# A change to a kernel

A Trainium2 kernel in Tile. Each change is traced through the code before it is run; then its result is given, and at the end why.

## The reference

~~~python
import jax, jax.numpy as jnp
from jax import lax
import numpy as np
D_MODEL = 2048
BATCH = 1
SEQ = 512
DEPTH = 1
CHUNK = 64
N_META = 16
HEAD_DIM = 128
D_ATTN = D_MODEL // 2
ATTN_HEADS = D_ATTN // HEAD_DIM
POOL_WINDOWS = (2, 4, 8, 16)
N_POOL_GROUPS = len(POOL_WINDOWS)
D_POOL = D_MODEL // 2
POOL_GROUP_DIM = D_POOL // N_POOL_GROUPS
D_FF = 11 * D_MODEL // 4
CONV_WIDTH = 3
Q_BLOCK = 128
EPS = 1e-6
SPLIT_SIZES = (D_ATTN, D_ATTN, D_ATTN, ATTN_HEADS, D_POOL, D_MODEL, D_MODEL)
SPLIT_IDX = tuple(int(i) for i in np.cumsum(SPLIT_SIZES)[:-1])
D_IN = sum(SPLIT_SIZES)
F_OFF = 3 * D_ATTN
kernel_name = 'hybrid_fox_pool_convffn'
def rmsnorm(x, g):
    xf = x.astype(jnp.float32)
    y = xf * lax.rsqrt(jnp.mean(xf * xf, axis=-1, keepdims=True) + EPS)
    return (y * g.astype(jnp.float32)).astype(x.dtype)
def forgetting_attention(q, k, v, logf):
    B, L, H, Dh = q.shape
    n_blocks = -(-L // Q_BLOCK)
    Lp = n_blocks * Q_BLOCK
    pad = ((0, 0), (0, Lp - L), (0, 0), (0, 0))
    q = jnp.pad(q, pad)
    k = jnp.pad(k, pad)
    v = jnp.pad(v, pad)
    logf = jnp.pad(logf, ((0, 0), (0, Lp - L), (0, 0)))
    c = jnp.cumsum(logf, axis=1)
    c = jnp.transpose(c, (0, 2, 1))
    scale = HEAD_DIM ** -0.5
    pos = jnp.arange(Lp)
    outs = []
    for i in range(n_blocks):
        q0, q1 = i * Q_BLOCK, (i + 1) * Q_BLOCK
        qb = q[:, q0:q1]
        kb = k[:, :q1]
        vb = v[:, :q1]
        s = jnp.einsum('bqhd,bkhd->bhqk', qb, kb).astype(jnp.float32) * scale
        bias = c[:, :, q0:q1, None] - c[:, :, None, :q1]
        mask = pos[q0:q1, None] >= pos[None, :q1]
        s = jnp.where(mask[None, None], s + bias, -jnp.inf)
        p = jax.nn.softmax(s, axis=-1).astype(vb.dtype)
        outs.append(jnp.einsum('bhqk,bkhd->bqhd', p, vb))
    o = jnp.concatenate(outs, axis=1)[:, :L]
    return o.reshape(B, L, H * Dh)
def multiscale_pool(u, pool_w, pool_scale):
    B, L, _ = u.shape
    uf = u.astype(jnp.float32).reshape(B, L, N_POOL_GROUPS, POOL_GROUP_DIM)
    csum = jnp.cumsum(uf, axis=1)
    pos = jnp.arange(L)
    outs = []
    for g, w in enumerate(POOL_WINDOWS):
        cg = csum[:, :, g]
        prev = jnp.pad(cg[:, :L - w], ((0, 0), (w, 0), (0, 0)))
        cnt = jnp.minimum(pos + 1, w).astype(jnp.float32)[None, :, None]
        outs.append((cg - prev) / cnt - uf[:, :, g])
    d = jnp.stack(outs, axis=2).astype(u.dtype)
    y = jnp.einsum('blgc,gcd->blgd', d, pool_w).reshape(B, L, D_POOL)
    return y * pool_scale
def mixer_block(h, w_in, b_in, w_attn_o, pool_w, pool_scale, w_pool_o, w_out):
    B, L, _ = h.shape
    z = h @ w_in + b_in
    q, k, v, f_logit, u, g_attn, g_pool = jnp.split(z, SPLIT_IDX, axis=-1)
    q = q.reshape(B, L, ATTN_HEADS, HEAD_DIM)
    k = k.reshape(B, L, ATTN_HEADS, HEAD_DIM)
    v = v.reshape(B, L, ATTN_HEADS, HEAD_DIM)
    logf = jax.nn.log_sigmoid(f_logit.astype(jnp.float32))
    attn = forgetting_attention(q, k, v, logf)
    pool = multiscale_pool(u, pool_w, pool_scale)
    m = jax.nn.sigmoid(g_attn) * (attn @ w_attn_o) + jax.nn.sigmoid(g_pool) * (pool @ w_pool_o)
    return m @ w_out
def causal_dwconv(a, conv_w, conv_b):
    L = a.shape[1]
    ap = jnp.pad(a, ((0, 0), (CONV_WIDTH - 1, 0), (0, 0)))
    out = conv_b
    for j in range(CONV_WIDTH):
        out = out + ap[:, j:j + L] * conv_w[j]
    return out
def conv_ffn(h, w_up, conv_w, conv_b, w_down):
    a = causal_dwconv(h @ w_up, conv_w, conv_b)
    gate, val = jnp.split(a, 2, axis=-1)
    return (jax.nn.gelu(gate, approximate=True) * val) @ w_down
def setup_inputs(seed: int = 0) -> dict:
    key = jax.random.key(seed)
    ks = jax.random.split(key, 18)
    f32 = jnp.float32
    nrm = lambda k, shape, s: jax.random.normal(k, shape, f32) * s
    gain = lambda k, n: jnp.ones((DEPTH, n), f32) + nrm(k, (DEPTH, n), 0.02)
    b_in = nrm(ks[4], (DEPTH, D_IN), 0.02)
    f_bias = jax.random.uniform(ks[5], (DEPTH, ATTN_HEADS), f32, 1.0, 5.0)
    b_in = b_in.at[:, F_OFF:F_OFF + ATTN_HEADS].add(f_bias)
    return {
        'x': nrm(ks[0], (BATCH, SEQ, D_MODEL), 1.0),
        'meta_tokens': nrm(ks[1], (N_META, D_MODEL), 1.0),
        'mix_pre_g': gain(ks[2], D_MODEL),
        'w_in': nrm(ks[3], (DEPTH, D_MODEL, D_IN), D_MODEL ** -0.5),
        'b_in': b_in,
        'w_attn_o': nrm(ks[6], (DEPTH, D_ATTN, D_MODEL), D_ATTN ** -0.5),
        'pool_w': nrm(ks[7], (DEPTH, N_POOL_GROUPS, POOL_GROUP_DIM, POOL_GROUP_DIM), POOL_GROUP_DIM ** -0.5),
        'pool_scale': jnp.ones((DEPTH, D_POOL), f32) + nrm(ks[8], (DEPTH, D_POOL), 0.1),
        'w_pool_o': nrm(ks[9], (DEPTH, D_POOL, D_MODEL), D_POOL ** -0.5),
        'w_out': nrm(ks[10], (DEPTH, D_MODEL, D_MODEL), D_MODEL ** -0.5),
        'mix_post_g': gain(ks[11], D_MODEL),
        'ffn_pre_g': gain(ks[12], D_MODEL),
        'w_ffn_up': nrm(ks[13], (DEPTH, D_MODEL, 2 * D_FF), D_MODEL ** -0.5),
        'ffn_conv_w': nrm(ks[14], (DEPTH, CONV_WIDTH, 2 * D_FF), CONV_WIDTH ** -0.5),
        'ffn_conv_b': nrm(ks[15], (DEPTH, 2 * D_FF), 0.02),
        'w_ffn_down': nrm(ks[16], (DEPTH, D_FF, D_MODEL), D_FF ** -0.5),
        'ffn_post_g': gain(ks[17], D_MODEL),
    }
def reference(x, meta_tokens, mix_pre_g, w_in, b_in, w_attn_o, pool_w, pool_scale, w_pool_o,
              w_out, mix_post_g, ffn_pre_g, w_ffn_up, ffn_conv_w, ffn_conv_b, w_ffn_down,
              ffn_post_g):
    B = x.shape[0]
    meta = jnp.broadcast_to(meta_tokens.astype(x.dtype)[None], (B, N_META, D_MODEL))
    r = jnp.concatenate([meta, x], axis=1)
    for l in range(DEPTH):
        h = rmsnorm(r, mix_pre_g[l])
        mix = mixer_block(h, w_in[l], b_in[l], w_attn_o[l], pool_w[l], pool_scale[l],
                          w_pool_o[l], w_out[l])
        r = r + rmsnorm(mix, mix_post_g[l])
        h = rmsnorm(r, ffn_pre_g[l])
        ff = conv_ffn(h, w_ffn_up[l], ffn_conv_w[l], ffn_conv_b[l], w_ffn_down[l])
        r = r + rmsnorm(ff, ffn_post_g[l])
    return r[:, N_META:]
_drawn_inputs = setup_inputs
def setup_inputs(seed=0):
    import zlib
    import numpy as np
    out = dict(_drawn_inputs(seed))
    spreads = {}
    factors = {'mix_pre_g': 2.981,
     'mix_post_g': 3.519,
     'ffn_pre_g': 3.493,
     'ffn_conv_b': 3.475,
     'ffn_post_g': 4.884}
    for name, (base, spread) in spreads.items():
        noise = np.random.default_rng([zlib.crc32(name.encode()), seed]).standard_normal(out[name].shape)
        drawn = base * np.exp(spread * noise) if base else spread * noise
        out[name] = __import__('jax').numpy.asarray(drawn.astype(out[name].dtype))
    for name, factor in factors.items():
        out[name] = (out[name] * factor).astype(out[name].dtype)
    return out
~~~

## The kernel

This version passes the check below. Parts that the changes do not touch are left out, as marked.

~~~python
from contextlib import ExitStack
import concourse.bass as bass
import concourse.tile as tile
from concourse import mybir
from concourse._compat import with_exitstack
F32 = mybir.dt.float32
F32R = mybir.dt.float32r
AF = mybir.ActivationFunctionType
OP = mybir.AluOpType
AX = mybir.AxisListType
PSUM = bass.MemoryType.PSUM
DRAM = bass.MemoryType.DRAM
RAW, HI, LO = 5, 4, 4
P = 128
D = 2048
KT = D // P
META = 16
SEQ = 512
L = META + SEQ
T0 = META - 2
NT = L - T0
NA = 258
NB = 256
HB = T0 + NA
H = 8
DFF = 5632
FT = DFF // P
GRP = 4
NG = FT // GRP
EPS = 1e-6
# ... lines 31 to 33 left out
C_G = [64, 80, 96, 112]
C_W = 128
C_B = C_W + 3 * 88
C_PS = C_B + 88
C_BF = C_PS + 8
C_N = C_BF + 1
def f32(ap):
    return ap.bitcast(F32)
@with_exitstack
def block(ctx, tc, xT, win, wf, wao, wpw, wpo, wout, wup, wdn, consts, out):
    nc = tc.nc
    ctx.enter_context(tc.manual_schedule())
    act, dve, pool, pe = nc.scalar, nc.vector, nc.gpsimd, nc.tensor
    cp = ctx.enter_context(tc.tile_pool(name="const", bufs=1))
    fp = ctx.enter_context(tc.tile_pool(name="act", bufs=70))
    wp = ctx.enter_context(tc.tile_pool(name="wts", bufs=2))
    sp = ctx.enter_context(tc.tile_pool(name="small", bufs=4))
    pp = ctx.enter_context(tc.tile_pool(name="psum", bufs=2, space=PSUM))
    dp = ctx.enter_context(tc.tile_pool(name="dram", bufs=1, space=DRAM))
    def F(name, dt=F32, n=L):
        return fp.tile([P, n], dt, name=name, tag="F")
    def mm_ps(name):
        return pp.tile([P, 1024], F32, name=name, tag="mm", bufs=3)
# ... lines 57 to 63 stand in the diff
    for h in range(H):
        order += [("in", h), ("in", 8 + h), ("in", 16 + h)]
    LAG = 4
    for i in range(16 + LAG):
        if i < 16:
            order.append(("in", 32 + i))
        if i >= LAG and (i - LAG) % 2 == 0:
            order.append(("ao", (i - LAG) // 2))
    order += [("in", 24 + j) for j in range(8)]
    LAG2 = 2
    for i in range(16 + LAG2):
        if i < 16:
            order.append(("in", 48 + i))
        if i == 0:
            order.append(("pw",))
        if i >= LAG2 and (i - LAG2) % 2 == 0:
            order.append(("po", (i - LAG2) // 2))
    order += [("out", i) for i in range(16)] * 2
    ups = lambda g: [("up", s * FT + g * GRP + f) for f in range(GRP) for s in (0, 1)]
# ... lines 83 to 91 left out
    raws, ready = [], []
    at = {"load": 0, "conv": 0, "use": 0}
    NL = 2 * len(order)
    def load_next():
        n = at["load"]
        if n < NL:
            key = order[n // 2]
            raw = wp.tile([P, 1024], F32, name="wraw", tag="wraw", bufs=RAW)
            c = 1024 * (n % 2)
            nc.sync.dma_start(raw, srcs[key[0]](*key[1:])[:, c:c + 1024])
            raws.append(raw)
            at["load"] += 1
    def convert_next(copy=act.copy):
        n = at["conv"]
        if n < NL - 8:
            if n == at["load"]:
                load_next()
            raw = raws[n]
            raws[n] = None
            hi = wp.tile([P, 1024], F32R, name="whi", tag="whi", bufs=HI)
            lo = wp.tile([P, 1024], F32R, name="wlo", tag="wlo", bufs=LO)
            copy(hi, raw)
# ... lines 114 to 137 stand in the diff
            split(raw, hi, lo)
            last_w.append((hi, lo))
            at["quarter"] += 1
            while at["load"] < min(NL, q // 2 + 1 + RAW):
                load_next()
        return last_w[i]
    last_w = []
    class Side:
        def __init__(self):
            self.gens, self.wait = [], 0.0
        def add(self, gen):
            self.gens.append(gen)
        def tick(self, us):
            if self.gens:
                self.wait -= us
            while self.gens and self.wait <= 0:
                try:
                    self.wait += next(self.gens[0])
                except StopIteration:
                    self.gens.pop(0)
        def finish(self):
            while self.gens:
                self.wait = 0.0
                self.tick(0.0)
    side = Side()
    def split(src, hi, lo):
        act.copy(hi, src)
        dve.tensor_tensor(lo, src, f32(hi), op=OP.subtract)
    def mm3(parts, nk, w, x):
        us = sum(3 * (xs.stop - xs.start) / 2330.0 for _, xs in parts)
        for k in range(nk):
            wh, wl = w(k)
            xh, xl = x(k)
            for j, (a, b) in enumerate(((wh, xh), (wh, xl), (wl, xh))):
                for po, xs in parts:
                    pe.matmul(po, a, b[:, xs], start=k == 0 and j == 0, stop=k == nk - 1 and j == 2)
            side.tick(us)
    ones = cp.tile([P, P], F32, name="ones")
# ... lines 176 to 239 stand in the diff
        yield 2.0
        act.activation(fa, fa, AF.Exp, scale=-1.0)
        dve.tensor_scalar(fb, fa, 1.0, None, op0=OP.add)
        act.activation(fc, fb, AF.Ln)
        yield 2.0
        dve.tensor_scalar(fb, fb, -1.0, None, op0=OP.add)
        dve.tensor_tensor(fa, fa, fb, op=OP.subtract)
        dve.tensor_tensor(fc, fc, fa, op=OP.add)
        dve.scalar_tensor_tensor(fx, fx, 0.0, fc, op0=OP.min, op1=OP.subtract)
        yield 2.0
        cur, nxt = fx, fa
        sh = 1
        while sh < L:
            dve.tensor_copy(nxt[:, :sh], cur[:, :sh])
# ... lines 254 to 264 stand in the diff
        dve.tensor_copy(ccol, pc[:, :32].rearrange("p (i h) -> p i h", h=H))
        pc2 = s_ps("pc2")
        pe.transpose(pc2[:2, :H], cur[:, T0:META], ident[:H, :H])
        dve.tensor_copy(ccol2, pc2[:2, :H])
        r["crow"] = crow_load(0)
        yield 3.0
    def proj(name, w, full):
        ps = mm_ps(name)
        parts = FULL if full else TAIL
        mm3([(ps[:, po], xs) for po, xs in parts], KT, w, lambda k: (xh[k], xl[k]))
        return ps[:, 248:776] if full else ps[:, 254:768]
    vmeta = cp.tile([P, H, META], F32, name="vmeta")
    ah, al = [None] * H, [None] * H
    s2 = cp.tile([2, H, META], F32, name="s2")
    def qkv(h):
        r = {}
        if h:
            r["crow"] = crow_load(h)
        def evac(nm, base, full, ps):
            cols = slice(0, L) if full else slice(T0, L)
            b = col(C_BIN + base + h)
            t = F("t_" + nm)
            dve.tensor_tensor(t[:, cols], ps, rstd[:, cols], op=OP.mult)
            if nm == "v":
                act.activation(t, t, AF.Identity, bias=b)
                r["v"] = t
                dve.tensor_copy(vmeta[:, h, :], t[:, :META])
            else:
                hi, lo = F(nm + "h", F32R), F(nm + "l", F32R)
                act.activation(hi[:, cols], t[:, cols], AF.Identity, bias=b)
                dve.scalar_tensor_tensor(lo[:, cols], t[:, cols], b, f32(hi[:, cols]), op0=OP.add, op1=OP.subtract)
# ... lines 296 to 304 stand in the diff
            for e in todo:
                evac(*e)
            todo = []
        return r
    def crow_load(h):
        crow = F("crow")
        nc.gpsimd.dma_start(crow, c_dram[h:h + 1, :].to_broadcast([P, L]))
        return crow
    def normalise(s, st, nk):
        dve.reciprocal(st[:, 3:4], st[:, 2:3])
        dve.tensor_scalar(s[:, :nk], s[:, :nk], st[:, 3:4], None, op0=OP.mult)
    def attention(h, r):
        yield 3.0
        qh, ql = r["q"]
        kh, kl = r["k"]
        vT = r["v"]
        vh, vl = F("vh", F32R, SEQ), F("vl", F32R, SEQ)
        vmh = sp.tile([META, P], F32R, name="vmh", bufs=2)
        vml = sp.tile([META, P], F32R, name="vml", bufs=2)
        pv = s_ps("pv")
        for j in range(4):
            pe.transpose(pv[:, P * j:P * (j + 1)], vT[:, META + P * j:META + P * (j + 1)], ident)
        split(pv, vh, vl)
# ... lines 328 to 339 stand in the diff
            nk = q0 + P
            dd = F("dd")
            act.activation(dd[:, :nk], r["crow"][:, :nk], AF.Identity, scale=-1.0, bias=ccol[:, i, h:h + 1])
            pool.affine_select(dd[:, q0:nk], dd[:, q0:nk], [[-1, P]], OP.is_ge, NEG, base=0, channel_multiplier=1)
            if i < 3:
                ps = s_ps("ps")
                parts = [(ps[:, :max(nk, 256)], slice(0, max(nk, 256)))]
                pss = ps[:, :nk]
            else:
                ps = mm_ps("ps3")
                parts = [(ps[:, po], xs) for po, xs in FULL]
                pss = ps[:, 248:776]
            for j, (a, b) in enumerate(((qh, kh), (qh, kl), (ql, kh))):
                for po, xs in parts:
                    pe.matmul(po, a[:, q0:nk], b[:, xs], start=j == 0, stop=j == 2)
            s = F("s")
            dve.scalar_tensor_tensor(s[:, :nk], pss, SCALE, dd[:, :nk], op0=OP.mult, op1=OP.add)
            st = sp.tile([P, 4], F32, name="st", bufs=6)
            dve.reduce_max(st[:, 0:1], s[:, :nk], axis=AX.X)
# ... lines 359 to 387 stand in the diff
            c = slice(P * j, P * (j + 1))
            steps.append((vh[:, c], vl[:, c], pth[j], ptl[j], min(P * j, 256)))
        for n, (a, b, c, d, q0) in enumerate(steps):
            for j, (u, w) in enumerate(((a, c), (a, d), (b, c))):
                pe.matmul(pa[:, q0:], u, w[:, q0:], start=n == 0 and j == 0, stop=n == 4 and j == 2)
        ah[h], al[h] = F("ah", F32R), F("al", F32R)
        split(pa, ah[h][:, META:], al[h][:, META:])
        yield 0
    def meta_queries():
        d2 = cp.tile([2, H, META], F32, name="d2")
        dve.tensor_tensor(d2, ccol2.unsqueeze(2).to_broadcast([2, H, META]), cmeta, op=OP.subtract)
        dve.scalar_tensor_tensor(s2, s2, SCALE, d2, op0=OP.mult, op1=OP.add)
        pool.affine_select(s2, s2, [[0, H], [-1, META]], OP.is_ge, NEG, base=T0, channel_multiplier=1)
        m2 = cp.tile([2, H], F32, name="m2")
        z2 = cp.tile([2, H], F32, name="z2")
        dve.reduce_max(m2, s2, axis=AX.X)
        dve.tensor_tensor(s2, s2, m2.unsqueeze(2).to_broadcast([2, H, META]), op=OP.subtract)
        act.activation(s2, s2, AF.Exp)
        dve.reduce_sum(z2, s2, axis=AX.X)
        dve.reciprocal(z2, z2)
        dve.tensor_tensor(s2, s2, z2.unsqueeze(2).to_broadcast([2, H, META]), op=OP.mult)
        mask = cp.tile([P, H, 2], F32, name="mask")
        m1 = cp.tile([P, H, 2], F32, name="m1")
# ... lines 411 to 417 stand in the diff
        dve.tensor_tensor(bd, pt[:, :2].unsqueeze(1).to_broadcast([P, H, 2]), mask, op=OP.mult)
        vm = cp.tile([P, P], F32, name="vm")
# ... lines 420 to 426 stand in the diff
            split(pa[:, 2 * h:2 * h + 2], ah[h][:, T0:META], al[h][:, T0:META])
        yield 0
    def last_attention(h, r):
        yield from attention(h, r)
        yield from meta_queries()
    side.add(norm_x())
    for h in range(H):
        r = qkv(h)
        side.add(attention(h, r) if h < H - 1 else last_attention(h, r))
    def gate(name, m):
        return gate_act(proj(name, weights("in", m), False), m)
    def gate_act(ps, m):
        t = F("gt")
        dve.tensor_tensor(t[:, T0:], ps, rstd[:, T0:], op=OP.mult)
        act.activation(t[:, T0:], t[:, T0:], AF.Sigmoid, bias=col(C_BIN + m))
        return t
    def half_proj(name, w, i, xs_h, xs_l):
        ps = mm_ps(name)
        mm3([(ps[:, po], xs) for po, xs in TAIL], 8, lambda k: w(8 * (i % 2) + k), lambda k: (xs_h[k], xs_l[k]))
        return ps[:, 254:768]
    mp, sig = [], {}
# ... lines 448 to 462 left out
    def pool_out(g, w):
        for a in range(2):
            ps = mm_ps("py")
# ... lines 466 to 468 left out
            hi, lo = F("yh", F32R), F("yl", F32R)
# ... lines 470 to 473 left out
    for j in range(8):
        ps = proj("pu", weights("in", 24 + j), True)
        u, d = F("u"), F("d")
        win_ = 2 << (j // 2)
        dve.tensor_tensor(u, ps, rstd, op=OP.mult)
        act.activation(u, u, AF.Identity, bias=col(C_BIN + 24 + j))
        a, sh, v = u, 1, 0
        while sh < win_:
# ... lines 482 to 488 left out
            a, sh = b, sh * 2
        dve.scalar_tensor_tensor(d[:, T0:], a[:, T0:], 1.0 / win_, u[:, T0:], op0=OP.mult, op1=OP.subtract)
        if win_ == 16:
            dve.scalar_tensor_tensor(d[:, T0:T0 + 1], a[:, T0:T0 + 1], 1.0 / (T0 + 1), u[:, T0:T0 + 1],
                                     op0=OP.mult, op1=OP.subtract)
        dh[j], dl[j] = F("dh", F32R), F("dl", F32R)
        split(d[:, T0:], dh[j][:, T0:], dl[j][:, T0:])
    for i in range(16 + LAG2):
        if i < 16:
            ps = proj("pgp", weights("in", 48 + i), False)
            if i == 0:
                w = weights("pw")
                for g in range(4):
                    pool_out(g, w)
            sig[i] = gate_act(ps, 48 + i)
        if i >= LAG2:
            j = i - LAG2
            if j % 2 == 0:
                w = weights("po", j // 2)
            ps = half_proj("ppo", w, j, yh, yl)
            t = sig.pop(j)
            dve.tensor_tensor(t[:, T0:], t[:, T0:], ps, op=OP.mult)
            dve.tensor_tensor(mp[j][:, T0:], mp[j][:, T0:], t[:, T0:], op=OP.add)
    del xh, xl
# ... lines 513 to 522 stand in the diff
    def mixer_out(e):
        o, n, c = HALF[e]
        mix = []
        acc = F("acc2")
        for i in range(KT):
            w = weights("out", i)
            ps = s_ps("pw")
            mm3([(ps[:, :n], slice(c, c + n))], KT, w, lambda k: (mh[k], ml[k]))
            t = F("mix", n=NA)
            act.copy(t[:, :n], ps[:, :n])
            mix.append(t)
            if i == 0:
                act.activation(acc[:, :n], ps[:, :n], AF.Square)
            else:
                sq = F("sq2", n=NA)
                act.activation(sq[:, :n], ps[:, :n], AF.Square)
                dve.tensor_tensor(acc[:, :n], acc[:, :n], sq[:, :n], op=OP.add)
# ... lines 540 to 546 stand in the diff
            if i < KT:
                xs[i] = F("x2", n=NA)
# ... lines 549 to 599 stand in the diff
        ps = s_ps("pu0")
        mm3([(ps[:, :n], slice(0, n))], KT, w,
            lambda k: (hb[e][k][:, :n], hb[e][k][:, NA:NA + n]))
        dve.tensor_tensor(z[:, o:o + n], ps[:, :n], rs2[:, o:o + n], op=OP.mult)
    def up_full(m):
        w = weights("up", m)
        ps = mm_ps("pup")
        for k in range(KT):
            wh, wl = w(k)
            for j in range(3):
                a = (wh, wh, wl)[j]
                b = (0, NA, 0)[j]
                for e, (o, n, c) in enumerate(HALF):
                    pe.matmul(ps[:, 254 + o:254 + o + n], a, hb[e][k][:, b:b + n],
                              start=k == 0 and j == 0, stop=k == KT - 1 and j == 2)
            side.tick(3 * NT / 2330.0)
        z = F("z")
# ... lines 617 to 624 stand in the diff
        for f in range(GRP):
            for m in (f, FT + f):
                if e == 0:
# ... lines 628 to 635 stand in the diff
            ps = s_ps("pd") if a % 2 else mm_ps("pdm")
            mm3([(ps[:, :n], slice(c0, c0 + n))], GRP, lambda k: w(4 * a + k), lambda k: acts[k])
            sink(4 * m4 + a, ps[:, :n])
    def accumulate(i, ps):
        if yacc[i] is None:
            yacc[i] = F("yacc", n=SEQ)
            act.copy(yacc[i], ps)
        else:
# ... lines 644 to 673 stand in the diff
            wh, wl = wl_[i]
            ps = s_ps("pd") if i % 2 else mm_ps("pdm")
            mm3([(ps[:, :256], slice(c0, c0 + 256))], GRP,
# ... lines 677 to 691 stand in the diff
    import numpy as np
    a = {k: np.asarray(v) for k, v in inputs.items()}
    r = np.concatenate([a["meta_tokens"], a["x"][0]], axis=0)
    w_in, b_in = a["w_in"][0], a["b_in"][0]
    cols = np.r_[0:3072, 3080:8200]
    def stationary(w):
        k, m = w.shape
        return w.reshape(k // P, P, m // P, P).transpose(2, 1, 0, 3)
    def pairs(w):
        s = stationary(w)
        return s.reshape(s.shape[0] // 2, 2, P, s.shape[2], P).transpose(0, 2, 1, 3, 4)
    def vec(v):
        return v.reshape(-1, P).T
    wd = a["w_ffn_down"][0].reshape(NG, GRP, P, 4, 4, P).transpose(0, 3, 2, 4, 1, 5)
    bf = np.zeros((P, 1), b_in.dtype)
    bf[:H, 0] = b_in[3072:3080]
    consts = np.concatenate(
        [vec(b_in[cols])] + [vec(a[n]) for n in ("mix_pre_g", "mix_post_g", "ffn_pre_g", "ffn_post_g")]
        + [vec(a["ffn_conv_w"][0][j]) for j in range(3)] + [vec(a["ffn_conv_b"][0]), vec(a["pool_scale"][0]), bf],
        axis=1)
    pw = np.stack([stationary(a["pool_w"][0][g]).transpose(1, 0, 2, 3) for g in range(4)])
# ... lines 713 to 719 stand in the diff
        "wout": stationary(a["w_out"][0]).reshape(KT, P, 2048),
        "wup": stationary(a["w_ffn_up"][0]).reshape(2 * FT, P, 2048),
        "wdn": wd.reshape(NG, 4, P, 2048),
        "consts": consts,
    }
    return {k: np.ascontiguousarray(v) for k, v in res.items()}
def kernel(**inputs):
    import numpy as np
    import concourse.bacc as bacc
    from concourse.bass_utils import run_bass_kernel_spmd
# ... lines 730 to 732 left out
    out = nc.dram_tensor("out", (KT, P, SEQ), F32, kind="ExternalOutput").ap()
# ... lines 734 to 737 left out
    return np.ascontiguousarray(got.transpose(2, 0, 1).reshape(1, SEQ, D))
~~~

## The check

Each version is built for the chip and then run in the instruction-level simulator with its race detector on. The run must end, and the outputs must be finite and agree with the reference within bounds. A version can fail by a data race, a semaphore race, a deadlock, NaN or inf, wrong values, a read of memory that it has not written, or a refusal by the build. The simulator fills memory that was never written with NaN and refuses most reads of bytes that still belong to an earlier tile. Tile gives a tile its slot at its first write; tiles of one tag take their slots in the order in which the code first writes them, while other ready work may be reordered; a deadlock over slots is found when the kernel is built.

## Change 1, to the kernel above

~~~diff
--- before.py
+++ after.py
@@ -57,7 +57,6 @@
     def s_ps(name):
         return pp.tile([P, 512], F32, name=name, tag="s", bufs=2)
     cs = cp.tile([P, C_N], F32, name="cs")
-    nc.gpsimd.dma_start(cs, consts)
     def col(i, n=1):
         return cs[:, i:i + n]
     order = []
@@ -114,24 +113,25 @@
             dve.tensor_tensor(lo, raw, f32(hi), op=OP.subtract)
             ready.append((hi, lo))
             at["conv"] += 1
-    def weights(*key):
+    def weights(*key, ahead=1):
         n = at["use"]
         assert order[n] == key, (order[n], key)
         at["use"] += 1
-        while at["conv"] < min(NL - 8, 2 * n + 4):
+        while at["conv"] < min(NL - 8, 2 * n + 2 + (2 if ahead else -1)):
             convert_next()
-        while at["load"] < min(NL, 2 * n + 4 + RAW):
+        while at["load"] < min(NL, 2 * n + 2 + 2 * ahead + RAW):
             load_next()
-        halves = ready[2 * n:2 * n + 2]
-        ready[2 * n:2 * n + 2] = [None, None]
         def w(t):
+            if t >= 8 and ahead:
+                while at["conv"] < min(NL - 8, 2 * n + 5):
+                    convert_next()
             c = P * (t % 8)
-            hi, lo = halves[t // 8]
+            hi, lo = ready[2 * n + t // 8]
             return hi[:, c:c + P], lo[:, c:c + P]
         return w
     def last_weights(i):
         at["quarter"] = at.get("quarter", 2 * NL - 2 * 4 * 2)
-        while at["quarter"] < min(2 * NL, 2 * NL - 16 + i + 4):
+        while at["quarter"] < min(2 * NL, 2 * NL - 16 + i + 5):
             q = at["quarter"]
             raw = raws[q // 2][:, 512 * (q % 2):512 * (q % 2 + 1)]
             hi, lo = F("dh", F32R, 512), F("dl", F32R, 512)
@@ -176,64 +176,100 @@
     pool.memset(ones, 1.0)
     ident = cp.tile([P, P], F32, name="ident")
     pool.affine_select(ident, ones, [[1, P]], OP.is_equal, 0.0, base=0, channel_multiplier=-1)
-    def rstd_from(acc, dst, pieces):
-        for c in pieces:
-            n = c.stop - c.start
-            ps = s_ps("ps_rs")
-            pe.matmul(ps[:, :n], ones, acc[:, c], start=True, stop=True)
-            a, s, r = F("rs_a", n=n), F("rs_s", n=n), dst[:, c]
-            dve.tensor_scalar(a, ps[:, :n], 1.0 / D, EPS, op0=OP.mult, op1=OP.add)
-            act.activation(s, a, AF.Sqrt)
-            dve.reciprocal(r, s)
-            dve.tensor_tensor(s, a, r, op=OP.mult)
-            dve.scalar_tensor_tensor(s, s, -0.5, r, op0=OP.mult, op1=OP.mult)
-            dve.scalar_tensor_tensor(r, s, 1.5, r, op0=OP.add, op1=OP.mult)
+    def rstd_from(accs, dst, n, ps=None):
+        if ps is None:
+            ps, c0 = s_ps("ps_rs"), 0
+            parts = [(slice(0, n), slice(0, n))]
+        else:
+            c0, parts = 248, FULL
+        for po, c in parts:
+            for j, t in enumerate(accs):
+                pe.matmul(ps[:, po], ones, t[:, c], start=j == 0, stop=j == len(accs) - 1)
+        a, s = F("rs_a", n=n), F("rs_s", n=n)
+        dve.tensor_scalar(a, ps[:, c0:c0 + n], 1.0 / D, EPS, op0=OP.mult, op1=OP.add)
+        act.activation(s, a, AF.Sqrt)
+        dve.reciprocal(dst, s)
+        dve.tensor_tensor(s, a, dst, op=OP.mult)
+        dve.scalar_tensor_tensor(s, s, -0.5, dst, op0=OP.mult, op1=OP.mult)
+        dve.scalar_tensor_tensor(dst, s, 1.5, dst, op0=OP.add, op1=OP.mult)
     FULL = [(slice(248, 512), slice(0, 264)), (slice(512, 776), slice(264, 528))]
     TAIL = [(slice(254, 512), slice(T0, HB)), (slice(512, 768), slice(HB, L))]
-    wfr = cp.tile([P, KT * H], F32, name="wfr")
+    wfr = cp.tile([P, KT * H + KT], F32, name="wfr")
+    xr = [F("xr") for _ in range(KT)]
     nc.sync.dma_start(wfr, wf)
-    xr = [F("xr") for _ in range(KT)]
     for k in range(KT):
         nc.sync.dma_start(xr[k], xT[k])
-        if k in (5, 11, 15):
+        if k in (1, 7, 13, 15):
             load_next()
+        if k == 2:
+            nc.sync.dma_start(cs, consts)
+    warm = sp.tile([P, 1], F32, name="warm", bufs=1)
+    dve.memset(warm, 0.0)
+    act.activation(warm, warm, AF.Identity)
     wf_s2 = [wp.tile([P, 8, P], F32R, name="wf_s", tag="wlo", bufs=LO) for _ in range(2)]
-    wfr3 = wfr.rearrange("p (k m) -> p k m", m=H)
-    for t, wf_s in enumerate(wf_s2):
+    wfr3 = wfr[:, :KT * H].rearrange("p (k m) -> p k m", m=H)
+    dve.memset(f32(wf_s2[0]), 0.0)
+    pool.memset(f32(wf_s2[1]), 0.0)
+    def split_f(t):
         src = wfr3[:, 8 * t:8 * t + 8]
-        dve.memset(f32(wf_s), 0.0)
-        act.copy(wf_s[:, :, 0:H], src)
-        dve.tensor_tensor(wf_s[:, :, 32:32 + H], src, f32(wf_s[:, :, 0:H]), op=OP.subtract)
+        act.copy(wf_s2[t][:, :, 0:H], src)
+        dve.tensor_tensor(wf_s2[t][:, :, 32:32 + H], src, f32(wf_s2[t][:, :, 0:H]), op=OP.subtract)
     xh = [F("xh", F32R) for _ in range(KT)]
     xl = [F("xl", F32R) for _ in range(KT)]
+    xacc = [F("acc"), F("acc")]
+    sq = {}
+    def square_sum(k):
+        if k >= 2:
+            (pool if k % 2 else dve).tensor_tensor(xacc[k % 2], xacc[k % 2], sq.pop(k), op=OP.add)
+    pf, pq = [s_ps("pf"), s_ps("pf")], mm_ps("pq")
+    w_f = lambda k: wf_s2[k // 8][:, k % 8]
+    w_q = None
     for k in range(KT):
-        g = col(C_G[0] + k)
+        g = wfr[:, KT * H + k:KT * H + k + 1]
+        if k == 0:
+            split_f(0)
         act.activation(xh[k], xr[k], AF.Identity, scale=g)
         dve.scalar_tensor_tensor(xl[k], xr[k], g, f32(xh[k]), op0=OP.mult, op1=OP.subtract)
-    convert_next(pool.tensor_copy)
-    convert_next(pool.tensor_copy)
-    pf = mm_ps("pf")
-    for k in range(KT):
+        if k == 1:
+            w_q = weights("in", 0, ahead=0)
+            split_f(1)
+        if k < 2:
+            act.activation(xacc[k], xr[k], AF.Square)
+        else:
+            sq[k] = F("sq")
+            if k % 2:
+                pool.tensor_tensor(sq[k], xr[k], xr[k], op=OP.mult)
+            else:
+                act.activation(sq[k], xr[k], AF.Square)
+        if k >= 3:
+            square_sum(k - 3)
         for j, b in enumerate((xh, xl)):
-            for po, xs in FULL:
-                pe.matmul(pf[:, po], wf_s2[k // 8][:, k % 8], b[k][:, xs], start=k == 0 and j == 0, stop=k == KT - 1 and j == 1)
+            for po, xs in zip(pf, (slice(0, 264), slice(264, L))):
+                pe.matmul(po[:, :264], w_f(k), b[k][:, xs], start=k == 0 and j == 0, stop=k == KT - 1 and j == 1)
+        for kk in ((), (0, 1))[k == 1] if k < 2 else (k,):
+            for j, (a, b) in enumerate(((0, xh), (0, xl), (1, xh))):
+                for po, xs in TAIL:
+                    pe.matmul(pq[:, po], w_q(kk)[a], b[kk][:, xs], start=kk == 0 and j == 0,
+                              stop=kk == KT - 1 and j == 2)
+        if k == 7:
+            convert_next()
+    for k in range(KT - 3, KT):
+        square_sum(k)
+    pq = pq[:, 254:768]
     rstd = cp.tile([P, L], F32, name="rstd")
     c_dram = dp.tile([H, L], F32, name="c_dram")
     ccol = cp.tile([P, 4, H], F32, name="ccol")
     ccol2 = cp.tile([2, H], F32, name="ccol2")
     cmeta = cp.tile([2, H, META], F32, name="cmeta")
     def norm_x():
-        acc = F("acc")
-        act.activation(acc, xr[0], AF.Square)
-        for k in range(1, KT):
-            act.activation(xr[k], xr[k], AF.Square)
-            dve.tensor_tensor(acc, acc, xr[k], op=OP.add)
-        yield 15.0
-        rstd_from(acc, rstd, [slice(0, 264), slice(264, L)])
+        yield 7.0
+        rstd_from(xacc, rstd, L, mm_ps("ps_rs"))
     def forget(r):
         fx, fa, fb, fc = (F(n)[:H] for n in ("fx", "fa", "fb", "fc"))
-        act.copy(fa, pf[32:32 + H, 248:776])
-        dve.tensor_tensor(fx, fa, pf[:H, 248:776], op=OP.add)
+        for e in range(2):
+            c = slice(264 * e, 264 * e + 264)
+            act.copy(fa[:, c], pf[e][32:32 + H, :264])
+            dve.tensor_tensor(fx[:, c], fa[:, c], pf[e][:H, :264], op=OP.add)
         dve.tensor_tensor(fx, fx, rstd[:H], op=OP.mult)
         act.activation(fx, fx, AF.Identity, bias=cs[:H, C_BF:C_BF + 1])
         act.activation(fa, fx, AF.Abs)
@@ -254,11 +290,10 @@
             dve.tensor_tensor(nxt[:, sh:], cur[:, sh:], cur[:, :L - sh], op=OP.add)
             cur, nxt = nxt, (fb if nxt is fa else fa)
             sh *= 2
-            if sh in (8, 64):
-                yield 2.0
+            yield 2.0
         nc.gpsimd.dma_start(c_dram, cur)
         nc.gpsimd.dma_start(cmeta, c_dram[:, :META].unsqueeze(0).to_broadcast([2, H, META]))
-        yield 6.0
+        yield 12.0
         pc = s_ps("pc")
         for i in range(4):
             pe.transpose(pc[:, 8 * i:8 * i + 8], cur[:, META + P * i:META + P * (i + 1)], ident[:H, :H])
@@ -296,9 +331,10 @@
                 r[nm] = (hi, lo)
         todo = []
         for nm, base, full in (("q", 0, False), ("k", 8, True), ("v", 16, True)):
+            if h == 0 and nm == "q":
+                todo.append((nm, base, full, pq))
+                continue
             todo.append((nm, base, full, proj("p" + nm, weights("in", base + h), full)))
-            if h == 0 and nm == "q":
-                continue
             if h == 0 and nm == "k":
                 side.finish()
                 side.add(forget(r))
@@ -328,12 +364,12 @@
         pvm = s_ps("pvm")
         pe.transpose(pvm[:META, :P], vT[:, :META], ident)
         split(pvm[:META, :P], vmh, vml)
-        yield 1.5
+        yield 2.0
         p2 = s_ps("p2")
         for j, (a, b) in enumerate(((qh, kh), (qh, kl), (ql, kh))):
             pe.matmul(p2[:, :256], a[:, T0:T0 + P], b[:, :256], start=j == 0, stop=j == 2)
         dve.tensor_copy(s2[:, h, :], p2[:2, :META])
-        yield 1.2
+        yield 1.5
         probs = [None] * 4
         for i in (3, 2, 1, 0):
             q0 = META + P * i
@@ -359,29 +395,29 @@
             dve.tensor_scalar(st[:, 1:2], st[:, 0:1], -1.0, None, op0=OP.mult)
             act.activation(s[:, :nk], s[:, :nk], AF.Exp, bias=st[:, 1:2], accum_out=st[:, 2:3])
             probs[i] = (s, st, nk)
-            yield 2.2
+            yield 2.6
             if i < 3:
                 normalise(*probs[i + 1])
         normalise(*probs[0])
-        yield 1.5
+        yield 2.5
         pth, ptl = [None] * 4, [None] * 4
         for j in (3, 2, 1, 0):
-            pt = s_ps("pt")
+            pt = (s_ps if j % 2 else mm_ps)("pt")
             for i in range(j, 4):
                 pe.transpose(pt[:, P * i:P * (i + 1)], probs[i][0][:, META + P * j:META + P * (j + 1)], ident)
             hi, lo = F("pth", F32R, SEQ), F("ptl", F32R, SEQ)
             if j == 3:
                 pool.memset(f32(hi[:, 256:384]), 0.0)
                 pool.memset(f32(lo[:, 256:384]), 0.0)
-            split(pt[:, P * j:], hi[:, P * j:], lo[:, P * j:])
+            split(pt[:, P * j:512], hi[:, P * j:], lo[:, P * j:])
             pth[j], ptl[j] = hi, lo
-            yield 1.2
+            yield 1.4
         pm = s_ps("pm")
         for i in range(4):
             pe.transpose(pm[:META, P * i:P * (i + 1)], probs[i][0][:, :META], ident)
         mh, ml = F("pth", F32R, SEQ), F("ptl", F32R, SEQ)
         split(pm[:META], mh[:META], ml[:META])
-        yield 2.8
+        yield 3.0
         pa = s_ps("pa")
         steps = [(vmh, vml, mh[:META], ml[:META], 0)]
         for j in range(4):
@@ -411,7 +447,7 @@
         on = ones[:, :16].rearrange("p (h q) -> p h q", q=2)
         pool.affine_select(m1, on, [[-META, H], [0, 2]], OP.is_ge, 0.0, base=0, channel_multiplier=1)
         pool.affine_select(mask, m1, [[META, H], [0, 2]], OP.is_ge, 0.0, base=META - 1, channel_multiplier=-1)
-        yield 2
+        yield 4.0
         pt = s_ps("pt2")
         pe.transpose(pt[:, :2], s2.rearrange("q h k -> q (h k)"), ident[:2, :2])
         bd = cp.tile([P, H, 2], F32, name="bd")
@@ -420,7 +456,7 @@
         pvm = s_ps("pvm2")
         pe.transpose(pvm[:, :P], vmeta.rearrange("p h k -> p (h k)"), ident)
         dve.tensor_copy(vm, pvm[:, :P])
-        yield 2
+        yield 4.0
         pa = s_ps("pa2")
         pe.matmul(pa[:, :16], vm, bd.rearrange("p h q -> p (h q)"), start=True, stop=True)
         for h in range(H):
@@ -513,10 +549,16 @@
     HALF = [(0, NA, T0), (NA, NB, HB)]
     mh = [F("mh", F32R) for _ in range(KT)]
     ml = [F("ml", F32R) for _ in range(KT)]
-    for o, n, c in HALF:
+    def split_m(e, ks):
+        o, n, c = HALF[e]
+        for k in ks:
+            split(mp[k][:, c:c + n], mh[k][:, c:c + n], ml[k][:, c:c + n])
+    def split_m_later():
         for k in range(KT):
-            split(mp[k][:, c:c + n], mh[k][:, c:c + n], ml[k][:, c:c + n])
-    del mp
+            yield 1.0
+            split_m(1, [k])
+    split_m(0, range(KT))
+    side.add(split_m_later())
     r_dram = dp.tile([KT, P, SEQ], F32, name="r_dram")
     hb = [[], []]
     rs2 = rstd[:, T0:]
@@ -540,7 +582,7 @@
         return mix, acc
     def mixer_norm(e, mix, acc, pace):
         o, n, c = HALF[e]
-        yield 2.0
+        yield 4.0
         rs1, acc2 = F("rs1", n=NA), F("acc3", n=NA)
         xs = [None] * (KT + 3)
         def x_load(i):
@@ -549,51 +591,58 @@
                 nc.sync.dma_start(xs[i][:, :n], xT[i][:, c:c + n])
         for i in range(3):
             x_load(i)
-        rstd_from(acc, rs1, [slice(0, n)])
-        for i in range(KT + 1):
+        rstd_from([acc], rs1[:, :n], n)
+        rows = []
+        for i in range(KT + 2):
             yield pace
             if i < KT:
                 t = mix[i]
                 dve.scalar_tensor_tensor(t[:, :n], t[:, :n], col(C_G[1] + i), rs1[:, :n], op0=OP.mult, op1=OP.mult)
-            if i:
-                lo_part()
-                if i > 1:
+            if i >= 2:
+                p, hl, g, sq = rows[i - 2]
+                dve.scalar_tensor_tensor(hl[:, NA:NA + n], p[:, :n], g, f32(hl[:, :n]), op0=OP.mult, op1=OP.subtract)
+                if i > 2:
                     pool.tensor_tensor(acc2[:, :n], acc2[:, :n], sq[:, :n], op=OP.add)
+                rows[i - 2] = None
             if i < KT:
-                dve.tensor_tensor(t[:, :n], t[:, :n], xs[i][:, :n], op=OP.add)
+                pool.tensor_tensor(t[:, :n], t[:, :n], xs[i][:, :n], op=OP.add)
                 xs[i] = None
                 x_load(i + 3)
-                hl = F("h2", F32R, 516)
-                g = col(C_G[2] + i)
-                act.activation(hl[:, :n], t[:, :n], AF.Identity, scale=g)
-                sq = F("sq3", n=NA) if i else acc2
-                act.activation(sq[:, :n], t[:, :n], AF.Square)
-                hb[e].append(hl)
+                rows.append((t, F("h2", F32R, 516), col(C_G[2] + i), F("sq3", n=NA) if i else acc2))
                 s = max(c, META)
                 nc.sync.dma_start(r_dram[i][:, s - META:c + n - META], t[:, s - c:n])
-                def lo_part(t=t, hl=hl, g=g):
-                    dve.scalar_tensor_tensor(hl[:, NA:NA + n], t[:, :n], g, f32(hl[:, :n]),
-                                             op0=OP.mult, op1=OP.subtract)
+            if 1 <= i <= KT:
+                p, hl, g, sq = rows[i - 1]
+                act.activation(hl[:, :n], p[:, :n], AF.Identity, scale=g)
+                act.activation(sq[:, :n], p[:, :n], AF.Square)
+                hb[e].append(hl)
         yield 3.0
-        rstd_from(acc2, rs2[:, o:o + n], [slice(0, n)])
-    side.add(mixer_norm(0, *mixer_out(0), 4.3))
+        rstd_from([acc2], rs2[:, o:o + n], n)
+    st = mixer_out(0)
+    side.finish()
+    side.add(mixer_norm(0, *st, 4.3))
     st = mixer_out(1)
     side.finish()
-    side.add(mixer_norm(1, *st, 1.9))
+    side.add(mixer_norm(1, *st, 1.75))
     yacc = [None] * KT
-    def up_conv(z, m):
-        a = F("cv", n=SEQ)
-        act.activation(a, z[:, 2:NT], AF.Identity, scale=col(C_W + 2 * 88 + m), bias=col(C_B + m))
-        dve.scalar_tensor_tensor(a, z[:, 1:NT - 1], col(C_W + 88 + m), a, op0=OP.mult, op1=OP.add)
-        dve.scalar_tensor_tensor(a, z[:, 0:SEQ], col(C_W + m), a, op0=OP.mult, op1=OP.add)
-        return a
-    def combine(zg, zv, f):
-        g, v = up_conv(zg, f), up_conv(zv, FT + f)
+    def combine(zg, zv, f, acts):
+        v, g = F("cv", n=SEQ), F("cv", n=SEQ)
+        ms = ((zg, g, f), (zv, v, FT + f))
+        for z, a, m in ms:
+            act.activation(a, z[:, 2:NT], AF.Identity, scale=col(C_W + 2 * 88 + m), bias=col(C_B + m))
+        yield 1.5
+        for z, a, m in ms:
+            dve.scalar_tensor_tensor(a, z[:, 1:NT - 1], col(C_W + 88 + m), a, op0=OP.mult, op1=OP.add)
+        for z, a, m in ms:
+            dve.scalar_tensor_tensor(a, z[:, 0:SEQ], col(C_W + m), a, op0=OP.mult, op1=OP.add)
         act.activation(g, g, AF.Gelu_apprx_tanh)
+        yield 2.0
         dve.tensor_tensor(g, g, v, op=OP.mult)
+        yield 0.7
         hi, lo = F("fh", F32R, SEQ), F("fl", F32R, SEQ)
         split(g, hi, lo)
-        return hi, lo
+        acts.append((hi, lo))
+        yield 0.1
     def up_half(e, m, z):
         o, n, c = HALF[e]
         w = weights("up", m)
@@ -617,8 +666,13 @@
         dve.tensor_tensor(z[:, :NT], ps[:, 254:768], rs2, op=OP.mult)
         return z
     def up_group(g):
-        return [combine(up_full(g * GRP + f), up_full(FT + g * GRP + f), g * GRP + f) for f in range(GRP)]
+        acts = []
+        for f in range(g * GRP, (g + 1) * GRP):
+            zg, zv = up_full(f), up_full(FT + f)
+            side.add(combine(zg, zv, f, acts))
+        return acts
     zs = {}
+    cur = []
     for e in range(2):
         if e == 1:
             side.finish()
@@ -628,8 +682,7 @@
                     zs[m] = F("z")
                 up_half(e, m, zs[m])
             if e == 1:
-                zs["act", f] = combine(zs.pop(f), zs.pop(FT + f), f)
-    cur = [zs["act", f] for f in range(GRP)]
+                side.add(combine(zs.pop(f), zs.pop(FT + f), f, cur))
     def down(g, m4, acts, c0, n, sink):
         w = weights("dn", g, m4)
         for a in range(4):
@@ -644,30 +697,45 @@
             dve.tensor_tensor(yacc[i], yacc[i], ps, op=OP.add)
     for g in range(NG - 1):
         nxt = up_group(g + 1)
+        assert len(cur) == GRP
         for m4 in range(4):
             down(g, m4, cur, 0, SEQ, accumulate)
         cur = nxt
-    rr = []
-    def load_rr():
-        for i in range(KT):
-            r = F("rr", n=SEQ)
-            nc.sync.dma_start(r, r_dram[i])
-            rr.append(r)
-            yield 1.0
-    def final(c0, acc):
-        yield 1.0
+    side.finish()
+    def final(c0, accs, rr):
+        yield 4.0
         rs3 = F("rs3", n=256)
-        rstd_from(acc, rs3, [slice(0, 256)])
-        for i in range(KT):
-            y = yacc[i][:, c0:c0 + 256]
-            dve.scalar_tensor_tensor(y, y, col(C_G[3] + i), rs3, op0=OP.mult, op1=OP.mult)
-            (dve if i % 3 == 2 else pool).tensor_tensor(y, y, rr[i][:, c0:c0 + 256], op=OP.add)
-            nc.sync.dma_start(out[i][:, c0:c0 + 256], y)
-            yield 0.9
+        rstd_from(accs, rs3, 256)
+        ys = [yacc[i][:, c0:c0 + 256] for i in range(KT)]
+        def scale(eng, i):
+            if c0:
+                eng.tensor_tensor(ys[i], ys[i], rs3, op=OP.mult)
+            else:
+                dve.scalar_tensor_tensor(ys[i], ys[i], col(C_G[3] + i), rs3, op0=OP.mult, op1=OP.mult)
+        def add_out(eng, i):
+            eng.tensor_tensor(ys[i], ys[i], rr[i // 2][:, 256 * (i % 2):256 * (i % 2) + 256], op=OP.add)
+            nc.sync.dma_start(out[i][:, c0:c0 + 256], ys[i])
+        for i in range(0, KT - 1, 3):
+            for f in (scale, add_out):
+                for j, eng in enumerate((dve, dve, pool)):
+                    f(eng, i + j)
+            yield 2.2
+        for f in (scale, add_out):
+            f(dve, KT - 1)
     wl_ = [None] * KT
     for e in range(2):
         c0 = 256 * e
         acc = F("acc4", n=256)
+        accs, todo = [acc], []
+        def square(i, y):
+            sq = F("sq4", n=256) if i else acc
+            act.activation(sq, y, AF.Square)
+            if e:
+                act.activation(y, y, AF.Identity, scale=col(C_G[3] + i))
+            if i >= KT - 3:
+                accs.append(sq)
+            elif i:
+                (dve if i % 2 else pool).tensor_tensor(acc, acc, sq, op=OP.add)
         for i in range(KT):
             if e == 0:
                 wl_[i] = last_weights(i)
@@ -677,15 +745,17 @@
                 lambda k: (wh[:, P * k:P * (k + 1)], wl[:, P * k:P * (k + 1)]), lambda k: cur[k])
             y = yacc[i][:, c0:c0 + 256]
             dve.tensor_tensor(y, y, ps[:, :256], op=OP.add)
-            if i == 0:
-                act.activation(acc, y, AF.Square)
-            else:
-                sq = F("sq4", n=256)
-                act.activation(sq, y, AF.Square)
-                (dve if i == KT - 1 else pool).tensor_tensor(acc, acc, sq, op=OP.add)
-        if e == 0:
-            side.add(load_rr())
-        side.add(final(c0, acc))
+            todo.append((i, y))
+            if i >= 2:
+                square(*todo.pop(0))
+        for t in todo:
+            square(*t)
+        rr = []
+        for i in range(0, KT, 2):
+            rr.append(F("rr", n=SEQ))
+            nc.sync.dma_start(rr[-1].rearrange("p (a n) -> p a n", a=2),
+                              r_dram[i:i + 2, :, c0:c0 + 256].rearrange("a p n -> p a n"))
+        side.add(final(c0, accs, rr))
     side.finish()
 _ORDER = ["xT", "win", "wf", "wao", "wpw", "wpo", "wout", "wup", "wdn", "consts"]
 def _arrange(inputs):
@@ -713,7 +783,8 @@
     res = {
         "xT": r.T.reshape(KT, P, L),
         "win": stationary(w_in[:, cols]).reshape(64, P, 2048),
-        "wf": w_in[:, 3072:3080].reshape(KT, P, H).transpose(1, 0, 2).reshape(P, KT * H),
+        "wf": np.concatenate([w_in[:, 3072:3080].reshape(KT, P, H).transpose(1, 0, 2).reshape(P, KT * H),
+                              vec(a["mix_pre_g"][0])], axis=1),
         "wao": pairs(a["w_attn_o"][0]).reshape(8, P, 2048),
         "wpw": pw.transpose(1, 0, 2, 3, 4).reshape(P, 2048),
         "wpo": pairs(a["w_pool_o"][0]).reshape(8, P, 2048),
~~~

### Trace

1. Hunks in order.
- The `cs` load leaves gpsimd and reappears on sync after `xT[2]`.
- `weights`: `ahead` flag, extra conversion at `t >= 8`; tags `wraw` (5), `whi` (4), `wlo` (4).
- `last_weights`: one quarter further ahead, two more `F` tiles early.
- `rstd_from`: several accumulators summed on PE, in an `s` or `mm` tile.
- Prologue: `wfr` gains 16 gain columns; `xacc`, `sq`; `pf` becomes two `s` tiles; `pq` an `mm` tile.
- `norm_x`, `forget`: new reads of `xacc`, `pf[e]`.
- Scan loop: `yield 2.0` on every trip; then `c_dram` write.
- `qkv`: head 0 takes `pq`.
- `attention`, `meta_queries`: longer yields; `pt` alternates `s` and `mm`.
- `split_m`: half 1 deferred to `side`.
- `mixer_norm`: two-deep pipeline `rows`, add on Pool.
- `combine`, `up_group`: generators appending to `acts`.
- `final`, `square`, `rr`: regrouped, `rr` holds two rows of 256.
- `_arrange`: `wf` has 128 + 16 columns, matching `wfr`.

2. Weight slots in the prologue. `wlo` holds `wf_s2[0]`, `wf_s2[1]`, half 0 (`ahead=0` gives `conv < 1`) and half 1 (`if k == 7: convert_next()`): four of four. `w_q(8)` reads `ready[1]`, appended at k = 7. The load bound is 2 + 0 + 5 = 7, so raw 6 needs the slot of raw 1. That conversion depends only on DMAs issued before raw 6, so no cycle forms. At n = 1, halves 2 to 5 take slots freed by prologue matmuls whose inputs are all traced earlier.

3. Is the conversion at `t >= 8` a slot cycle? Where the key before has been used up, it makes half 2n+4, which needs half 2n. In `mm3`, `w(8)` is called after the matmuls of k = 0 to 7 are traced, so half 2n is released by work already queued. `down` reaches t = 8 at a = 2, after a = 0 and 1. The body of `pool_out` is left out.

4. PSUM in the prologue. `pf[0]`, `pf[1]` and the two banks of `pq` carry four groups in four banks. `kk` is () at k = 0, (0, 1) at k = 1, then (k,), so `start` falls on kk = 0, j = 0 and `stop` on kk = 15, j = 2. Tag `mm` holds `pq`, `pk` and `ps_rs`: three of three, and `pv` follows the evacuation of `pq`. Both `s` slots stay taken until the first segment of `forget`, and `norm_x` uses `mm_ps`, so no `s` tile is wanted before then.

5. `xacc`. k = 0, 1 write by Square; `square_sum(k - 3)` covers 2 to 12 in the loop and the tail loop covers 13 to 15. Pool operands `xr`, `sq`, `xacc` are all SBUF. `cs` is first read in `evac`, traced after its DMA.

6. Who writes `c_dram` before its first read? The writer is `nc.gpsimd.dma_start(c_dram, cur)` in `forget`. A reader stands at the top of `qkv`: `if h: r["crow"] = crow_load(h)`, which issues `dma_start(crow, c_dram[h:h + 1, :].to_broadcast([P, L]))`. `forget` is added after `side.finish()` at h = 0, nm = "k", with `wait` at 0. Until `qkv(1)` starts, only the `v` projection ticks: 16 ticks of 3 × 528 / 2330 = 0.680, in total 10.88.

7. Yields in front of the write. Three of 2.0 come before the scan, giving 6. The passing code yields at `sh in (8, 64)` only, total 10, reached at tick 15 (10.20), so the write was traced inside `qkv(0)`. The scan has ten trips (sh = 1 to 512), and each now yields 2.0, total 6 + 20 = 26. At tick 16 the generator has resumed after five yields, that is at the third scan trip. The lines between `side.add(forget(r))` and the `evac` loop are printed and hold no further `side.finish()`. `side.add(attention(0, r))` only appends.

8. Consequence. `crow_load(1)` is traced at 10.88 and the write of `c_dram` at about 26, inside the `k` projection of head 1. Dependencies follow trace order, so the read has no writer to wait for, and the later write is ordered behind the read. Row 1 of `c_dram`, 528 floats, is read unwritten and broadcast to 128 partitions. The Trainium skill, DMA: Bandwidth & Descriptors, states that only a wait on the first DMA's completion orders a dependent DMA, and here even the issue order is reversed. Heads 2 to 7 load at 43.3 or later and head 0 loads inside `forget`, so only head 1 is hit. If the read were let through, the NaN fill would pass through `dd` and `s` into `ah[1]` and the output.

9. `F` slots in attention, given the longer lag. One head of projections takes 32.4 and one attention 28, starting at 41. At the peak of head 5: `xh`/`xl` 32, `ah`/`al` 10, temporaries 14 (`vh`, `vl`, four `s`, eight `pth`/`ptl`), head 6 six, one `crow`: 63 of 70. `meta_queries` ends near 274, before the fifth gate ends near 291; the loop that follows it is left out. `pt[:, P * j:512]` matches the 512-wide `hi` for both tile kinds.

10. `split_m_later` is drained by the `side.finish()` after `mixer_out(0)`, before `mixer_out(1)` reads columns 272 to 528. In `mixer_norm`, `hl[:, :n]` and `sq` of row i−1 are written one trip before the `lo` part and the `acc2` add read them; trips 16 and 17 drain rows 14 and 15. Peak count near trip 12: 32 + 17 + 3 `xs` + 1 `sq3` + 3 + 12 `mix` + 1 `sq2` = 69, one below the limit.

11. `combine` yields 4.3 in total, shorter than one `up_full` (10.6). The last one of a group finishes in the next `up_group` or in `down`, so `len(cur) == GRP` holds. Peak: 32 + 16 + 8 + 6 + 2 + 2 = 66.

12. Tail. At the end of e = 0: 32 weight quarters, 8 `cur`, 16 `yacc`, 4 `accs`, 8 `rr` = 68. `square` squares before the in-place gain at e = 1, and `scale` then multiplies by `rs3` only. `range(0, 15, 3)` covers 0 to 14 and the last pair covers 15. `rr[i // 2]` at column 256 × (i % 2) is row i of `r_dram`, written in columns 0 to 256 and 256 to 512 by the two halves.

13. Weighing. The slot counts of steps 2, 9, 10 and 12 are tight but close. The fault of steps 6 to 8 is fixed by trace order and so occurs on every schedule, early in the run. The forecast is a failure at `crow_load(1)`, a read of `c_dram` before anything has written it. A report as NaN is the second possibility, since it would come from the same read.

Verdict before the run: it reads memory that it has not written, or goes out of bounds (chance of passing: 4 in 100).

### Result

The version produced NaN or inf.

~~~text
NonfiniteError: c_dram_421 has 67584 nan elements, 100%
~~~

## Trying a fix

Step 8 found this fault: the 67584 NaN elements of `c_dram_421` are 128 × 528, all of `crow_load(1)`'s broadcast read. The repair must trace every load after the write, whatever the yields; the start of `attention` guarantees that, being queued behind `forget`.

~~~diff
--- before.py
+++ after.py
@@ -314,6 +314,4 @@
     def qkv(h):
         r = {}
-        if h:
-            r["crow"] = crow_load(h)
         def evac(nm, base, full, ps):
             cols = slice(0, L) if full else slice(T0, L)
@@ -351,4 +349,6 @@
         dve.tensor_scalar(s[:, :nk], s[:, :nk], st[:, 3:4], None, op0=OP.mult)
     def attention(h, r):
+        if h:
+            r["crow"] = crow_load(h)
         yield 3.0
         qh, ql = r["q"]
~~~

Side generators run one after another, so `attention(1, r)` cannot start before `forget` has written `c_dram`; head 0 keeps its load there. The load still precedes its first use by three yields. Each `crow` takes its `F` slot later, which lowers the count of live tiles. All other trace order stays as in the version that built and reached the simulator. The remaining risk is a second fault, hidden until now, in the later phases. Chance of passing: 88 in 100.

The patched version passed the check.

The run confirms that loading `crow` at the start of `attention` removes the NaN and that no second fault fails the check; the patched version was not run on a chip. The patch cures the fault and keeps every yield of the change. For heads 1 to 7 it gives up the early load ahead of `attention`.

The forecast says "Each `crow` takes its `F` slot later". Head 0's does not move: its load stays in `forget`.

## Why change 1 failed

The deciding rule comes from the code: trace order is set by `Side.tick`, and a read traced before the write has no writer to wait for. Before the change, pacing alone protected these lines: five yields of 2.0 put the write at tick 15 of the 16 in head 0's `v` projection. `tick` advances only `self.gens[0]`, so `attention` needs no such margin. A chip would be harmed too: head 1 would take its bias from stale DRAM bytes (not run).

The trace in hindsight. Steps 6 to 8 decided it. The message came as NaN in `c_dram`, which step 13 ranked second.

Step 6, "with `wait` at 0": `norm_x` ends at tick 11 of the `k` projection, leaving 7 − 7.48 = −0.48. The write falls near 25.5, still inside head 1's `k` projection.

Step 8, "43.3 or later": one head takes 10.59 + 2 × 10.88 = 32.35, and 10.88 + 32.35 = 43.2.

Step 10, "is drained by the `side.finish()`": the ticks of `mixer_out(0)` add up to 256 × 3 × 258 / 2330 = 85.0, so they end `split_m_later`, whose yields add up to 16, before that call. The call only guarantees it.

Steps 3 and 9 rested partly on left-out lines. The failing version was built, which settles the doubts of steps 2, 9, 10 and 12 about a slot deadlock, and the patched version passed the whole check.

To carry over. When yields are added to a generator paced by ticks, add up the yields in front of each of its writes and compare them with the ticks before the first read traced outside that generator. A read that neither the queue of generators nor a `side.finish()` places behind the write is ordered only by those numbers.
